# A change to a kernel

A Trainium2 kernel in Tile. Each change is traced through the code before it is run; then its result is given, and at the end why.

## The inputs

From the reference program:

~~~python
D_MODEL = 1024
BATCH = 1
SEQ = 2048
DEPTH = 1
D_MIX = 2 * D_MODEL
D_MLSTM = D_MIX // 2
NH_MLSTM = 8
DH_MLSTM = D_MLSTM // NH_MLSTM
MLSTM_CHUNK = 128
D_LRU = D_MIX - D_MLSTM
NB_LRU = 8
BS_LRU = D_LRU // NB_LRU
LRU_C = 8.0
CONV_W = 4
N_EXPERTS = 32
N_GROUPS = 8
EXPERTS_PER_GROUP = N_EXPERTS // N_GROUPS
TOP_K = 2
D_FF = D_MODEL // 2
MOE_BLOCK = 128
DEEPNORM_ALPHA = (2 * DEPTH) ** 0.25
DEEPNORM_BETA = (8 * DEPTH) ** -0.25
LN_EPS = 1e-5
N_IN = 4 * D_MLSTM + 2 * NH_MLSTM + 2 * D_LRU
IN_SPLITS = (2 * D_MLSTM, 3 * D_MLSTM, 4 * D_MLSTM, 4 * D_MLSTM + NH_MLSTM,
             4 * D_MLSTM + 2 * NH_MLSTM, 4 * D_MLSTM + 2 * NH_MLSTM + D_LRU)
kernel_name = "hymba_mlstm_rglru_deepnorm_grouped_moe"
~~~

The reference program's inputs, by name, type and shape:

~~~text
x: float32 [1, 2048, 1024]
c: float32 [1, 1024]
w_ada: float32 [1, 1024, 6144]
b_ada: float32 [1, 6144]
w_in: float32 [1, 1024, 6160]
b_in: float32 [1, 6160]
w_conv_m: float32 [1, 4, 2048]
b_conv_m: float32 [1, 2048]
mh_norm_g: float32 [1, 1024]
w_conv_r: float32 [1, 4, 1024]
b_conv_r: float32 [1, 1024]
w_a: float32 [1, 8, 128, 128]
b_a: float32 [1, 1024]
w_x: float32 [1, 8, 128, 128]
b_x: float32 [1, 1024]
lru_lambda: float32 [1, 1024]
lru_norm_g: float32 [1, 1024]
w_out: float32 [1, 2048, 1024]
w_router: float32 [1024, 32]
b_router: float32 [32]
w_gate: float32 [1, 32, 1024, 512]
w_up: float32 [1, 32, 1024, 512]
w_down: float32 [1, 32, 512, 1024]
ln_g: float32 [1, 2, 1024]
ln_b: float32 [1, 2, 1024]
~~~

## The kernel

This version passes the check below. Parts that the changes do not touch are left out, as marked.

~~~python
import math
import concourse.bass as bass
import concourse.tile as tile
from concourse import mybir
from concourse.masks import make_identity
F32 = mybir.dt.float32
F32R = mybir.dt.float32r
I32 = mybir.dt.int32
AF = mybir.ActivationFunctionType
ALU = mybir.AluOpType
PSUM = bass.MemoryType.PSUM
DRAM = bass.MemoryType.DRAM
P = 128
D = 1024
S = 2048
KD = D // P
NT = S // P
CH = 512
NCHUNK = S // CH
JC = CH // P
NH = 8
EPS = 1e-5
ALPHA = 2.0 ** 0.25
NE = 32
DFF = 512
BIG = 1e30
LROW = S // P * NE
# ... lines 28 to 37 left out
    def at(self, d, f):
        self.pieces.setdefault(self.n + d, []).append(f)
# ... lines 40 to 52 left out
def mixer_phase(tc, A, cn, ps, slots, y_dram, rows_dram, dec_dram, mods_dram, early):
    nc = tc.nc
    ident = cn["ident"]
# ... lines 56 to 63 left out
    with es:
        kp = es.enter_context(tc.tile_pool(name="kp", bufs=1, reuse_waits="tile"))
        sp = es.enter_context(tc.tile_pool(name="sp", bufs=4, reuse_waits="tile"))
        xp = es.enter_context(tc.tile_pool(name="xp", bufs=4, reuse_waits="tile"))
        tp = es.enter_context(tc.tile_pool(name="tp", bufs=1, reuse_waits="tile"))
        right = es.enter_context(contextlib.ExitStack())
        up = right.enter_context(tc.tile_pool(name="up", bufs=2, side="right", reuse_waits="tile"))
        wp = right.enter_context(tc.tile_pool(name="wp", bufs=5, side="right", reuse_waits="tile"))
        top = es.enter_context(contextlib.ExitStack())
        lp = top.enter_context(tc.tile_pool(name="lp", bufs=1, reuse_waits="tile"))
        rp = top.enter_context(tc.tile_pool(name="rp", bufs=2, reuse_waits="tile"))
        def mm(*a, **k):
            tc.keep_in_program_order(nc.tensor.matmul(*a, **k))
        def tpose(o, i, idn=ident):
            tc.keep_in_program_order(nc.tensor.transpose(o, i, idn))
        def X(shape=(P, D)):
            return xp.tile(list(shape), F32, tag="x", name="x")
        def T(tag, bufs=1, shape=(P, CH), dt=F32):
            pool = lp if tag in ("wab", "xc", "g", "l1", "l2", "l3", "l4", "l5") else tp
            return pool.tile(list(shape), dt, tag=tag, name=tag, bufs=bufs)
# ... lines 84 to 86 left out
            return ps.tile([P, CH], F32, tag="tr", name="tr", bufs=2)
# ... lines 88 to 110 left out
        def stats(x, keep=lambda op: op):
# ... lines 112 to 120 left out
        def stats_s(x, step, s=None):
# ... lines 122 to 136 left out
        def norm(x, s, keep=lambda op: op):
# ... lines 138 to 175 left out
        def log1p_exp_neg_abs(x, z, p, w, keep=lambda op: op):
# ... lines 177 to 245 left out
        LRU, HEAD = (4112, 5136), (0, 1024, 2048, 3072)
        order = [(LRU, 0), (LRU, 1), (HEAD, 0)] + [u for n in range(1, NH - 1) for u in ((HEAD, n), (LRU, n + 1))]
# ... lines 248 to 251 left out
        def raw_w(i):
            raw = rp.tile([P, KD, P], F32, tag="raw", name="raw")
            return raw, nc.sync.dma_start(raw, w_in[:, seq[i]:seq[i] + P].rearrange("(k p) n -> p k n", p=P))
        def split_w(i, raw, keep=lambda op: op, eng=nc.vector):
            wh = wp.tile([P, KD, P], F32R, tag="wh", name="wh")
            wl = wp.tile([P, KD, P], F32R, tag="wl", name="wl")
            keep(nc.scalar.activation(wh, raw, AF.Copy))
            keep(eng.tensor_sub(wl, raw, wh.bitcast(F32)))
            wq[i] = (wh, wl)
            wstate["next"] += 1
            wstate["free"] -= 1
        def load_w():
            while wstate["free"] > 0 and wstate["next"] < len(seq):
                split_w(wstate["next"], raw_w(wstate["next"])[0])
        def passes(wh, wl, uh, ul):
            return ((wh, ul), (wh, uh), (wl, uh)) if wl else ((wh, ul), (wh, uh))
        def proj(wh, wl, c, m=P):
            p = done.pop((id(wh), c), None)
# ... lines 270 to 272 left out
            ab = passes(wh, wl, *uT[c])
            for k in range(KD):
                for n, (a, b) in enumerate(ab):
                    mm(p[:m], a[:, k, :], b[:, k, :], start=(k + n == 0), stop=(k == KD - 1 and n == len(ab) - 1))
                if k in (1, 3, 5):
                    slots.within((k + 1) // 2)
# ... lines 279 to 286 stand in the diff
                slots.end()
        def gates(c):
            p = proj(ifw, None, c, 104)
            ift = T("kw", 1)[0:104]
            nc.scalar.activation(ift, p[0:104], AF.Identity, bias=bif)
            cc_ = colsC[c % 2]
            r = {}
            def g1():
                t = ptr().rearrange("p (j n) -> p j n", n=P)
                for j in range(JC):
                    tpose(t[:, j, 0:104], ift[:, j * P:(j + 1) * P], ident[:104, :104])
# ... lines 298 to 306 left out
            def g2():
                pb = ptr()[:, 480:480 + JC * NH].rearrange("p (j n) -> p j n", n=NH)
                mm(pb, tri, r["lf"], start=True, stop=True)
                ab = sp.tile([P, JC, 40], F32, tag="ab", name="ab", bufs=1)
# ... lines 311 to 314 left out
            def g3():
# ... lines 316 to 324 left out
                for j in range(JC):
# ... lines 326 to 328 left out
                    nxt = mp[:, j + 1:j + 2] if j < JC - 1 else gcar
# ... lines 330 to 368 left out
        def head(h, c, W):
# ... lines 370 to 448 left out
            def p3():
                for pr in range(JC // 2):
                    nm_ = ps.tile([P, 2, 130], F32, tag="pair", name="pair", bufs=2)
                    for jj in range(2):
                        j = 2 * pr + jj
                        js = slice(j * P, (j + 1) * P)
                        first = (c == 0 and j == 0)
# ... lines 456 to 481 left out
            at(0, p1)
            at(0.5 if last else 1, p2)
            at(1 if last else 2, p3)
            at(2 if last else 4, p4)
            end_slot()
        def lru(b, c, W):
# ... lines 488 to 491 left out
            xc = conv(xx, w(0), w(1), w(2), w(3), colB[:, 64 + b:65 + b], "xc")
# ... lines 493 to 495 left out
            g = T("g", 2)
            nc.scalar.activation(g, p, AF.Identity, bias=colB[:, 40 + b:41 + b])
            g2 = T("l4", 1)
            nc.scalar.activation(g2, g, AF.Square)
            nc.gpsimd.tensor_scalar(g2, g2, GC1, GC0, ALU.mult, ALU.add)
            nc.vector.tensor_mul(g2, g2, g)
# ... lines 502 to 507 stand in the diff
                nc.sync.dma_start(raw[:, 1, :], A["w_x"][0, b])
                wh, wl = (T("wab", 2, (P, 2, P), F32R) for _ in range(2))
                nc.scalar.activation(wh, raw, AF.Copy)
                nc.gpsimd.tensor_sub(wl, raw, wh.bitcast(F32))
# ... lines 512 to 525 stand in the diff
                nc.scalar.activation(thi, pi_, AF.Tanh, scale=0.5, bias=hbg[:, 8 + b:9 + b])
                t = T("l3", 1)
                nc.scalar.activation(t, thr, AF.Tanh, scale=sp2[:, b:b + 1], bias=sp2[:, b:b + 1])
                nc.scalar.activation(thr, thr, AF.Exp, scale=sp4[:, b:b + 1], bias=sp4[:, b:b + 1])
                nc.vector.scalar_tensor_tensor(t, thr, 1.0, t, ALU.add, ALU.mult)
# ... lines 531 to 533 left out
                nc.vector.scalar_tensor_tensor(thi, thi, 1.0, xc, ALU.add, ALU.mult)
# ... lines 535 to 538 left out
            hn = T("hn", 1)
            def q2():
                t1 = ptr()
                for j in range(JC):
                    tpose(t1[:, j * P:(j + 1) * P], g[:, j * P:(j + 1) * P])
# ... lines 544 to 549 left out
                                     bc(ss[:, :, None], [P, JC, P]))
            def q3():
                t2 = ptr()
                for j in range(JC):
                    tpose(t2[:, j * P:(j + 1) * P], hn[:, j * P:(j + 1) * P])
# ... lines 555 to 561 stand in the diff
            acc = X()
            was = {}
            def load(k):
                if k < KD:
                    was[k] = X()
                    nc.sync.dma_start(was[k], A["w_ada"][0, k * P:(k + 1) * P, (2 + i) * D:(3 + i) * D])
            def step(k):
                load(k + 2)
                wa = was.pop(k)
                if k == 0:
                    op = nc.vector.tensor_scalar(acc, wa, cc[:, 0:1], None, ALU.mult)
                else:
                    op = nc.vector.scalar_tensor_tensor(acc, wa, cc[:, k:k + 1], acc, ALU.mult, ALU.add)
                tc.keep_in_program_order(op)
            def row():
                row = X()[0:1]
                nc.sync.dma_start(row, A["b_ada"][:, (2 + i) * D:(3 + i) * D])
                for q in range(2):
                    p = pacc()
                    mm(p[0:1], ones[:, 0:1], acc[:, q * CH:(q + 1) * CH], start=True, stop=True)
                    nc.vector.tensor_add(row[:, q * CH:(q + 1) * CH], row[:, q * CH:(q + 1) * CH], p[0:1])
# ... lines 583 to 592 left out
        def load_ada(g):
            wa = up.tile([P, KD, CH], F32, tag="uh" if g % 2 else "ul", name="wa")
            for k in range(KD):
                src = A["w_ada"][0, k * P:(k + 1) * P, 0:2 * D].rearrange("p (s n) -> p s n", s=2)
# ... lines 597 to 599 left out
        def ada_sums(g, wa):
            a = T("cvq", 2)
            def step(k):
                if k == 0:
                    pin(nc.vector.tensor_scalar(a, wa[:, k, :], cc[:, k:k + 1], None, ALU.mult))
                else:
                    pin(nc.vector.scalar_tensor_tensor(a, wa[:, k, :], cc[:, k:k + 1], a, ALU.mult, ALU.add))
            return a, [lambda k=k: step(k) for k in range(KD)]
        def ada_cols(g, a):
# ... lines 609 to 613 left out
            ks = slice(2 * g, 2 * g + 2)
# ... lines 615 to 617 left out
        def parts(c, ks, todo):
            uh, ul = uT[c]
            for (wh, wl), m, p in todo:
                for k in ks:
                    ab = passes(wh, wl, uh, ul)
# ... lines 623 to 633 left out
        raws = [raw_pinned(0), raw_pinned(1)]
# ... lines 635 to 658 left out
        first = [((ifw, None), 104, bank("sc", 1))] + [(wq[i], P, bank("acc", 3)) for i in range(2)]
# ... lines 660 to 666 left out
        raws = [raw_pinned(2), raw_pinned(3)]
# ... lines 668 to 714 left out
        for (wh, _), _, p in first + second:
# ... lines 716 to 735 left out
        for half in range(2):
# ... lines 737 to 790 left out
def out_phase(tc, A, cn, ps, slots, y_dram, mods_dram, z_dram, u2_dram, lists, ring):
    nc = tc.nc
    ident, ones, tri, expm, gcol = (cn[k] for k in ("ident", "ones", "tri", "mhalf", "gcol"))
    from contextlib import ExitStack
    with ExitStack() as es:
        woh = [None] * 16
        wol = [None] * 16
        def pool(name, bufs=1, side=None):
            return es.enter_context(tc.tile_pool(name=name, bufs=bufs, side=side, reuse_waits="tile"))
# ... lines 800 to 809 left out
        def mm(*a, **k):
            tc.keep_in_program_order(nc.tensor.matmul(*a, **k))
        def tpose(o, i, idn=ident):
            tc.keep_in_program_order(nc.tensor.transpose(o, i, idn))
        order = list(range(15, -1, -1))
# ... lines 815 to 868 left out
        raws = {order[0]: load_wo(order[0], X0)}
        with ExitStack() as first:
            yq = first.enter_context(tc.tile_pool(name="yq", bufs=1, reuse_waits="tile"))
# ... lines 872 to 901 left out
        tp = pool("tp2", 2)
        sp = pool("sp2", 2)
# ... lines 904 to 911 left out
        for nm, src in (("g1", mods_dram[0:1]), ("lg", A["ln_g"][0, 0:1]), ("lb", A["ln_b"][0, 0:1]),
                        ("sc2", mods_dram[2:3]), ("sh2", mods_dram[1:2])):
            rowt[nm] = kp.tile([P, D], F32, name="row_" + nm)
            nc.sync.dma_start(rowt[nm], src.to_broadcast([P, D]))
        for m, h, lo in late:
# ... lines 917 to 926 left out
        nc.gpsimd.iota(it8, pattern=[[1, 8]], base=-OFF, channel_multiplier=0, allow_small_or_imprecise_dtypes=True)
        nc.gpsimd.iota(it32, pattern=[[1, NE]], base=-OFF, channel_multiplier=0, allow_small_or_imprecise_dtypes=True)
        macc = kp.tile([P, NE], F32, name="macc")
        nc.gpsimd.memset(macc, OFF / NE - 1.0 / P)
        src = kp.tile([P, NT, 2, 2], F32, name="src")
# ... lines 932 to 959 left out
            nc.vector.scalar_tensor_tensor(x, x, mv[:, 0:1], rowt["lg"], ALU.subtract, ALU.mult)
            nc.vector.scalar_tensor_tensor(x, x, rs, rowt["lb"], ALU.mult, ALU.add)
# ... lines 962 to 976 left out
                pt = ps.tile([P, CH], F32, tag="tr", name="tr", bufs=2)
# ... lines 978 to 982 left out
        def route2(t, r):
            pr = ps.tile([P, 2, 130], F32, tag="pair", name="rt", bufs=2).rearrange("p a b -> p (a b)")
            aff = sp.tile([P, NE], F32, tag="aff", name="aff")
            def part(k):
# ... lines 987 to 991 left out
        def route3(t, r):
# ... lines 993 to 998 left out
            hi = sp.tile([P, 16], F32, tag="hi", name="hi")
            lo = sp.tile([P, 16], F32, tag="lo", name="lo")
            nc.vector.tensor_max(hi, v[:, :, 0], v[:, :, 1])
            nc.vector.tensor_tensor(lo, v[:, :, 0], v[:, :, 1], ALU.min)
            h2 = hi.rearrange("p (g a) -> p g a", a=2)
# ... lines 1004 to 1012 left out
            def first(vals, n, it, tag, m=None, op=ALU.is_equal):
# ... lines 1014 to 1024 left out
            places = sp.tile([P, 2], F32, tag="places", name="places")
            o1 = first(sel, NE, it32, "1", places[:, 0:1])
            nc.vector.scalar_tensor_tensor(sel, o1, -3.0 * BIG, sel, ALU.mult, ALU.add)
            o2 = first(sel, NE, it32, "2", places[:, 1:2])
            M = sp.tile([P, NE], F32, tag="M", name="M")
            nc.vector.tensor_add(M, o1, o2)
            r["M"], r["o"], r["i"] = M, (o1, o2), places
            gt = sp.tile([P, 2], F32, tag="gt", name="gt")
            tmp = sp.tile([P, NE], F32, tag="tmp", name="tmp")
# ... lines 1034 to 1038 left out
            nc.vector.tensor_scalar(src[:, t, :, 1], gt, den, None, ALU.mult)
        def route4(t, r):
            rk = r["pr"][:, 192:192 + NE]
            mm(rk, tri, r["M"], start=True, stop=False)
            mm(rk, ones, macc, start=False, stop=True)
            q = sp.tile([P, 2], F32, tag="q", name="q")
            for j, o in enumerate(r["o"]):
                tmp = sp.tile([P, NE], F32, tag="tmp", name="tmp")
                nc.vector.scalar_tensor_tensor(tmp, rk, 1.0, o, ALU.mult, ALU.mult, accum_out=q[:, j:j + 1])
# ... lines 1048 to 1060 stand in the diff
                    in_=src[:, t, j, :], in_offset=None)
        for ls in lists:
            nc.sync.dma_start(ls.rearrange("(p f) c -> p (f c)", p=P), zero)
        nc.sync.dma_start(z_dram[S:S + P, :], zero)
        for t in range(NT):
            if t + 1 < NT:
# ... lines 1067 to 1069 left out
        pc = ps.tile([P, 2, 130], F32, tag="pair", name="rt", bufs=2).rearrange("p a b -> p (a b)")
        mm(pc[:, 0:NE], ones, macc, start=True, stop=True)
        nc.vector.tensor_scalar(cn["cnt"], pc[:, 0:NE], 1.0 - OFF * P / NE, None, ALU.add)
def moe_phase(tc, A, cn, u2_dram, lists, z_dram, mods_dram, out, nstat=4):
    nc = tc.nc
    ident, cnt = cn["ident"], cn["cnt"]
    SPL, LATE = 15, 9
    RAW, AHEAD = 39 - 2 * SPL, SPL - 12
    NZ = 6
    order = [4 * (i % 8) + i // 8 for i in range(NE)]
    from contextlib import ExitStack
    with ExitStack() as es:
        tp = es.enter_context(tc.tile_pool(name="tp3", bufs=1, reuse_waits="tile"))
        sp = es.enter_context(tc.tile_pool(name="sp3", bufs=1, reuse_waits="tile"))
        wp = es.enter_context(tc.tile_pool(name="wp3", bufs=SPL, reuse_waits="tile"))
        ps = es.enter_context(tc.tile_pool(name="ps3", bufs=3, space=PSUM, reuse_waits="tile"))
        keep = tc.keep_in_program_order
        def mm(*a, **k):
            keep(nc.tensor.matmul(*a, **k))
        def tpose(o, i, idn=ident):
            keep(nc.tensor.transpose(o, i, idn))
        def copy(o, i, scale=1.0):
# ... lines 1092 to 1105 stand in the diff
                    op = queue.dma_start(t.rearrange("p (k f) -> p k f", f=DFF), src.rearrange("(k p) f -> p k f", p=P))
                else:
# ... lines 1108 to 1165 stand in the diff
                for k in range(4):
                    kk = 4 * q + k
                    tpose(pt[:, k * P:(k + 1) * P], xg[:, kk * P:(kk + 1) * P])
                pts[q] = pt.rearrange("p (k t) -> p k t", t=P)
            def out(q):
# ... lines 1171 to 1177 stand in the diff
            step(1)
            out(0)
# ... lines 1180 to 1192 stand in the diff
                keep(nc.vector.tensor_mul(th[:, qs[q]], th[:, qs[q]], pu[q][:, 0:DFF // 2]))
            def hid_t(q):
                for k in range(qs[q].start, qs[q].stop, P):
                    tpose(pth[:, k:k + P], th[:, k:k + P])
# ... lines 1197 to 1203 stand in the diff
                        mm(pd[n], a[:, ks], b[:, n * CH:(n + 1) * CH], start=(k == 0 and b is dh and a is hh),
                           stop=(k == 3 and a is hl))
            th = tp.tile([P, DFF], F32, tag="th", name="th")
            hh = tp.tile([P, DFF], F32R, tag="hh", name="hh")
            hl = tp.tile([P, DFF], F32R, tag="hl", name="hl")
            if first:
                high(e, *range(AHEAD, 9))
                low(e, *range(AHEAD, 8))
            tags = (("gu", 2), ("gu", 2), ("gui", 1)) if first else (("gui", 1), ("tr", 3), ("tr", 3))
            pg, *pu = (lambda: [ps.tile([P, CH], F32, tag=t, name="pgu", bufs=n) for t, n in tags])()
            for ks in (range(4), range(4, KD)):
                for n in range(3):
                    ffn(pg, 0, slice(0, DFF), n, ks)
            keep(nc.scalar.activation(th, pg, AF.Silu))
            if first:
                high(e, 9, 10, 11)
                low(e, *range(8, LATE))
            for q, n in ((0, 0), (0, 1), (1, 0), (0, 2)):
                ffn(pu[q], 4, qs[q], n)
            hid(0)
            if first:
                low(e, LATE)
            pth = ps.tile([P, CH], F32, tag="tr", name="tr", bufs=3)
# ... lines 1227 to 1232 left out
            if nxt:
                nxt, step, out = turn(nxt)
                step(0)
            pd = [ps.tile([P, CH], F32, tag="pd", name="pd", bufs=2) for _ in range(2)]
            down(0)
            hid_t(1)
            if nxt:
                step(1)
                out(0)
            if first:
                low(e, *range(LATE + 2, 12))
                high(e + 1, 0)
            if nxt:
                out(1)
            for k in range(1, 4):
                down(k)
            if first:
                low(e + 1, 0)
                for k in range(1, AHEAD):
                    high(e + 1, k)
                    low(e + 1, k)
            yo = tp.tile([P, D], F32, tag="yo" if first else "yoi", name="yo")
            for n in range(2):
                ns = slice(n * CH, (n + 1) * CH)
                if first and e + 1 < NE:
                    copy(yo[:, ns], pd[n], scale=gate)
# ... lines 1259 to 1292 stand in the diff
            pd = [ps.tile([P, CH], F32, tag="pd", name="pd", bufs=2) for _ in range(2)]
            def hid_t(q):
                pt = ps.tile([P, CH], F32, tag="tr", name="tr", bufs=3)
# ... lines 1296 to 1327 stand in the diff
                keep(nc.gpsimd.tensor_mul(yo, yo, g2row[0:yo.shape[0]]))
            return yo, row
        def scatter(yo, row, to, **k):
            keep(nc.gpsimd.indirect_dma_start(out=to, out_offset=bass.IndirectOffsetOnAxis(ap=row, axis=0),
# ... lines 1332 to 1341 stand in the diff
            st = sp.tile([P, 16], F32, tag="st", name="st")[0:n]
            mv, rs = st[:, 12:14], st[:, 14:15]
            for i in range(2):
                ns = slice(i * CH, (i + 1) * CH)
                nc.vector.tensor_add(x[:, ns], x[:, ns], z[0:n, ns])
                nc.vector.bn_stats(st[:, 6 * i:6 * i + 6], x[:, ns])
# ... lines 1348 to 1350 left out
            nc.vector.scalar_tensor_tensor(x, x, mv[:, 0:1], lg[0:n], ALU.subtract, ALU.mult)
            nc.vector.scalar_tensor_tensor(x, x, rs, lb[0:n], ALU.mult, ALU.add)
            return x, row
        def stats_z(x, keep=lambda op: op):
            st = sp.tile([P, 3], F32, tag="sz", name="sz", bufs=4)
            nmu, ss, rs = (st[:, i:i + 1] for i in range(3))
            nc.scalar.activation(junk, x, AF.Copy, scale=-1.0 / D, accum_out=nmu)
            nc.scalar.activation(junk, x, AF.Square, bias=nmu, accum_out=ss)
            keep(nc.vector.tensor_scalar(rs, ss, 1.0 / D, EPS, ALU.mult, ALU.add))
            keep(nc.gpsimd.tensor_tensor(rs, rs, cn["mhalf"][:, 0:1], ALU.pow))
            return nmu, rs
        def norm_z(t, x, st, keep=lambda op: op):
            nmu, rs = st
# ... lines 1364 to 1389 stand in the diff
                    with tc.If(n > (b + 1) * P):
                        if b + 1 < nstat:
                            more(i, n, b + 1, f2, xs, put)
                        else:
                            nb = nc.values_load(nblk[0:1, e:e + 1], min_val=0, max_val=S // P)
# ... lines 1395 to 1422 stand in the diff
            norm_z(t, xz[t], stats_z(xz[t]))
        def rest():
            nxt = stats_z(xz[NZ], keep)
            for t in range(NZ, NT):
                cur, nxt = nxt, stats_z(xz[t + 1], keep) if t + 1 < NT else None
                norm_z(t, xz[t], cur, keep)
            scatter(*fin, out)
        def put(o, beside=lambda: None):
            r = finish(o, gather_z(o[1]))
# ... lines 1432 to 1438 stand in the diff
def program(tc, A, out):
    from contextlib import ExitStack
    with ExitStack() as es:
        cp = es.enter_context(tc.tile_pool(name="cp", bufs=1, reuse_waits="tile"))
        dp = es.enter_context(tc.tile_pool(name="dp", bufs=1, space=DRAM))
        cn = consts(tc, cp)
        y_dram = [dp.tile([16, P, CH], F32, name=f"y_dram{c}") for c in range(NCHUNK)]
        rows_dram = dp.tile([2, NH, S], F32, name="rows_dram")
        dec_dram = dp.tile([NCHUNK, NH, JC], F32, name="dec_dram")
        mods_dram = dp.tile([4, D], F32, name="mods_dram")
        z_dram = dp.tile([S + P, D], F32, name="z_dram")
        u2_dram = dp.tile([S, D], F32, name="u2_dram")
        lists = [dp.tile([P * LROW, 2], F32, name=f"list{j}") for j in range(2)]
        with tc.tile_pool(name="ps", bufs=1, space=PSUM, reuse_waits="tile") as ps:
            slots = Slots()
            ring = []
            outs = out_phase(tc, A, cn, ps, slots, y_dram, mods_dram, z_dram, u2_dram, lists, ring)
            def early(X):
                ring.append(X)
                next(outs)
            mixer = mixer_phase(tc, A, cn, ps, slots, y_dram, rows_dram, dec_dram, mods_dram, early)
            for step in (mixer, outs, mixer, outs):
                next(step, None)
        moe_phase(tc, A, cn, u2_dram, lists, z_dram, mods_dram, out)
def consts(tc, cp):
    nc = tc.nc
    cn = {}
    ident = cp.tile([P, P], F32, name="ident")
# ... lines 1467 to 1471 left out
    nc.gpsimd.affine_select(mask, mask, pattern=[[1, P]], compare_op=ALU.is_ge, fill=BIG, base=0,
                            channel_multiplier=-1)
    tri = cp.tile([P, P], F32, name="tri")
    nc.gpsimd.affine_select(tri, ones, pattern=[[1, P]], compare_op=ALU.is_ge, fill=0.0, base=0,
                            channel_multiplier=-1)
# ... lines 1477 to 1482 left out
    cn["cnt"] = cp.tile([P, NE], I32, name="cnt")
    cn.update(ident=ident, ones=ones, mask=mask, mhalf=mhalf, tiny=tiny)
# ... lines 1485 to 1488 left out
def kernel(**inputs):
# ... lines 1490 to 1493 left out
    arrays, A = {}, {}
    for name in _INS:
        a = np.ascontiguousarray(inputs[name])
        arrays[f"in_{name}_dram"] = a
        A[name] = nc.dram_tensor(f"in_{name}_dram", a.shape, mybir.dt.from_np(a.dtype), kind="ExternalInput").ap()
# ... lines 1499 to 1503 left out
~~~

## The check

Each version is built for the chip and then run in the instruction-level simulator with its race detector on. The run must end, and the outputs must be finite and agree with the reference within bounds. A version can fail by a data race, a semaphore race, a deadlock, NaN or inf, wrong values, a read of memory that it has not written, or a refusal by the build. The simulator fills memory that was never written with NaN and refuses most reads of bytes that still belong to an earlier tile. Tile gives a tile its slot at its first write; tiles of one tag take their slots in the order in which the code first writes them, while other ready work may be reordered; a deadlock over slots is found when the kernel is built.

## Change 1, to the kernel above

~~~diff
--- before.py
+++ after.py
@@ -279,8 +279,8 @@
             return p
         done = {}
         beforehand = [False]
-        when = {0: (0.25, 1.5, 3, 5), (0, 0): (0.25, 1, 2.75, 4), (1, 0): (1.25, 2, 4, 5.5),
-                1: (1, 3.25, 4.75, 7), (0, 1): (0.25, 1.5, 4, 5.5), (1, 1): (0.25, 1.5, 4, 6)}
+        when = {0: (0.25, 1.5, 3, 5), (0, 0): (1, 2.75, 4), (1, 0): (2, 4, 5.5),
+                1: (1, 3.25, 4.75, 7), (0, 1): (1.5, 4, 5.5), (1, 1): (1.5, 4, 6)}
         at = slots.at
         def end_slot():
             if not beforehand[0]:
@@ -502,6 +502,11 @@
             nc.scalar.activation(g2, g2, AF.Tanh)
             nc.vector.scalar_tensor_tensor(g, g2, 1.0, g, ALU.add, ALU.mult)
             r = {}
+            def whole():
+                w = T("wab", 2, (P, 2, P))
+                nc.sync.dma_start(w[:, 0, :], A["w_a"][0, b])
+                nc.sync.dma_start(w[:, 1, :], A["w_x"][0, b])
+                r["ab"] = ((w, xc),)
             def q0():
                 raw = rp.tile([P, KD, P], F32, tag="raw", name="raw")[:, 0:2, :]
                 nc.sync.dma_start(raw[:, 0, :], A["w_a"][0, b])
@@ -512,14 +517,13 @@
                 xh, xl = T("l4", 1, dt=F32R), T("l5", 1, dt=F32R)
                 nc.scalar.activation(xh, xc, AF.Copy)
                 nc.vector.tensor_sub(xl, xc, xh.bitcast(F32))
-                r["w"], r["x"] = (wh, wl), (xh, xl)
+                r["ab"] = (wh, xh), (wl, xh), (wh, xl)
             def q1():
-                (wh, wl), (xh, xl) = r["w"], r["x"]
                 pr_, pi_ = pacc(), pacc()
+                n = len(r["ab"])
                 for i, p_ in enumerate((pr_, pi_)):
-                    mm(p_, wh[:, i, :], xh, start=True, stop=False)
-                    mm(p_, wl[:, i, :], xh, start=False, stop=False)
-                    mm(p_, wh[:, i, :], xl, start=False, stop=True)
+                    for k, (w, x) in enumerate(r["ab"]):
+                        mm(p_, w[:, i, :], x, start=(k == 0), stop=(k == n - 1))
                 thr = T("l1", 1)
                 nc.scalar.activation(thr, pr_, AF.Tanh, scale=0.5, bias=hbg[:, b:b + 1])
                 thi = T("l2", 1)
@@ -555,7 +559,12 @@
                 y = T("y", 2)
                 nc.scalar.activation(y, t2, AF.Copy)
                 nc.sync.dma_start(y_dram[c][8 + b], y)
-            for d, f in zip(when.pop((b, c), (0.25, 1.5, 4.5, 6.5)), (q0, q1, q2, q3)):
+            *first, q1_, q2_, q3_ = when.pop((b, c), (0.5, 2.25, 5.25, 7.25))
+            if first:
+                at(first[0], q0)
+            else:
+                whole()
+            for d, f in (q1_, q1), (q2_, q2), (q3_, q3):
                 at(d, f)
             end_slot()
         def ada_part(i):
@@ -1048,13 +1057,15 @@
             nc.vector.tensor_add(macc, macc, r["M"])
             qi = sp.tile([P, 2], I32, tag="qi", name="qi")
             nc.vector.tensor_copy(qi, q)
-            nc.vector.tensor_scalar(qi, qi, P - 1, None, ALU.bitwise_and)
-            lo = sp.tile([P, 2], F32, tag="qlo", name="qlo")
-            nc.vector.tensor_copy(lo, qi)
+            lo = sp.tile([P, 2], I32, tag="qlo", name="qlo")
+            nc.vector.tensor_scalar(lo, qi, P - 1, None, ALU.bitwise_and)
+            nc.vector.tensor_scalar(qi, qi, 7, 5, ALU.arith_shift_right, ALU.arith_shift_left)
+            nc.vector.tensor_scalar(q, lo, P // 2, 1.0 - P, ALU.is_ge, ALU.mult)
+            nc.vector.scalar_tensor_tensor(q, lo, 2.0, q, ALU.mult, ALU.add)
+            nc.vector.tensor_sub(src[:, t, :, 0], src[:, t, :, 0], q)
+            nc.vector.tensor_add(r["i"], r["i"], qi)
             ri = sp.tile([P, 2], I32, tag="ri", name="ri")
-            nc.vector.scalar_tensor_tensor(q, q, NE / P, r["i"], ALU.mult, ALU.add)
-            nc.vector.scalar_tensor_tensor(ri, lo, LROW - NE / P, q, ALU.mult, ALU.add)
-            nc.vector.tensor_sub(src[:, t, :, 0], src[:, t, :, 0], lo)
+            nc.vector.scalar_tensor_tensor(ri, q, float(LROW), r["i"], ALU.mult, ALU.add)
             for j in range(2):
                 nc.gpsimd.indirect_dma_start(
                     out=lists[j], out_offset=bass.IndirectOffsetOnAxis(ap=ri[:, j:j + 1], axis=0),
@@ -1092,14 +1103,14 @@
             keep(nc.scalar.activation(o, i, AF.Copy, scale=scale))
         def sub(o, a, b):
             keep(nc.vector.tensor_sub(o, a, b))
-        raws = {}
-        ws = {}
-        nload = [0]
-        def load(upto, queue=nc.sync):
-            while nload[0] < min(upto, 12 * NE):
-                e, i = divmod(nload[0], 12)
+        def places(tag, n, dt):
+            return [wp.tile([P, D], dt, tag=f"{tag}{i}", name=f"{tag}{i}", bufs=1) for i in range(n)]
+        raws, whs, wls = places("raw", RAW, F32), places("wh", SPL, F32R), places("wl", SPL, F32R)
+        def load(j, queue=nc.sync):
+            if j < 12 * NE:
+                e, i = divmod(j, 12)
                 e = order[e]
-                t = wp.tile([P, D], F32, tag="raw", name="raw", bufs=RAW)
+                t = raws[j % RAW]
                 if i < 8:
                     k = i % 4
                     src = A["w_up" if i >= 4 else "w_gate"][0, e, 256 * k:256 * (k + 1), :]
@@ -1108,58 +1119,64 @@
                     op = queue.dma_start(t, A["w_down"][0, e, P * (i - 8):P * (i - 7), :])
                 if queue is nc.gpsimd:
                     keep(op)
-                raws[nload[0]] = t
-                nload[0] += 1
+        def ws(j):
+            return whs[j % SPL], wls[j % SPL]
         def high(e, *ks):
-            if e < NE:
-                for i in ks:
-                    i += 12 * e
-                    h = wp.tile([P, D], F32R, tag="wh", name="wh", bufs=SPL)
-                    copy(h, raws[i])
-                    ws[i] = [h]
+            for j in (12 * e + k for k in ks if e < NE):
+                copy(ws(j)[0], raws[j % RAW])
         def low(e, *ks):
-            if e < NE:
-                for i in ks:
-                    i += 12 * e
-                    lo = wp.tile([P, D], F32R, tag="wl", name="wl", bufs=SPL)
-                    sub(lo, raws.pop(i), ws[i][0].bitcast(F32))
-                    ws[i].append(lo)
-                    load(i + 1 + RAW)
+            for j in (12 * e + k for k in ks if e < NE):
+                h, lo = ws(j)
+                sub(lo, raws[j % RAW], h.bitcast(F32))
+                load(j + RAW)
         g2row = tp.tile([P, D], F32, name="g2row")
         nc.scalar.dma_start(g2row, mods_dram[3:4].to_broadcast([P, D]))
         NB = nstat * NE
-        spare = sp.tile([P, 1], F32, name="spare")
-        nc.gpsimd.iota(spare, pattern=[[0, 1]], base=S, channel_multiplier=1, allow_small_or_imprecise_dtypes=True)
+        H = P // 2
+        spare = sp.tile([P, 2], F32, name="spare")
+        for i in range(2):
+            nc.gpsimd.iota(spare[:, i:i + 1], pattern=[[0, 1]], base=S, channel_multiplier=i + 1,
+                           allow_small_or_imprecise_dtypes=True)
+        def sums(src, m, n, into):
+            ls = [into] + [tp.tile([P, D], F32, tag="yoi", name="l1")[0:m, 0:2 * n].rearrange("p (n c) -> p n c", c=2)]
+            for j in range(2):
+                nc.sync.dma_start(ls[j], src(j))
+            nc.vector.tensor_add(into, *ls)
         def entries(src, n, tag):
-            ls = []
-            for j in range(2):
-                l = sp.tile([P, n, 2], F32, tag=f"l{j}" + tag, name=f"l{j}")
-                nc.sync.dma_start(l, src(j))
-                ls.append(l)
-            nc.vector.tensor_add(ls[0], ls[0], ls[1])
+            l = sp.tile([P, n, 2], F32, tag="l" + tag, name="l")
+            sums(src, P, n, l)
             rows = sp.tile([P, 2, n], I32, tag="rows" + tag, name="rows")
-            nc.vector.tensor_scalar(rows[:, 1, :], ls[0][:, :, 0], spare, None, ALU.add)
+            nc.vector.tensor_scalar(rows[:, 1, :], l[:, :, 0], spare[:, 0:1], None, ALU.add)
             keep(nc.vector.tensor_scalar(rows[:, 0, :], rows[:, 1, :], S - 1, None, ALU.bitwise_and))
-            return rows, ls[0][:, :, 1]
+            return rows, l[:, :, 1]
         nblk = sp.tile([P, NE], I32, name="nblk", bufs=1)
         nc.vector.tensor_scalar(nblk, cnt, P - 1, None, ALU.add)
         nc.vector.tensor_scalar(nblk, nblk, 7, None, ALU.arith_shift_right)
         lv = [ls.rearrange("(p f) c -> p f c", p=P) for ls in lists]
         rows_b, gate_b = entries(lambda j: lv[j][:, 0:NB, :], NB, "")
+        lh = [ls.rearrange("(p f) c -> p f c", p=H) for ls in lists]
+        half = tp.tile([P, D], F32, tag="xgi", name="half", bufs=2)[0:H, 0:2 * NB].rearrange("p (n c) -> p n c", c=2)
+        sums(lambda j: lh[j][:, 0:NB, :], H, NB, half)
+        rows_h = sp.tile([H, NB], I32, name="rows_h")
+        gate_h = sp.tile([H, NB], F32, name="gate_h")
+        nc.vector.tensor_scalar(rows_h, half[:, :, 0], spare[0:H, 1:2], None, ALU.add)
+        nc.vector.tensor_copy(gate_h, half[:, :, 1])
         def gather(row, xg, src=u2_dram):
             keep(nc.gpsimd.indirect_dma_start(out=xg, out_offset=None, in_=src,
                                               in_offset=bass.IndirectOffsetOnAxis(ap=row, axis=0)))
             return xg
         def fetch(e, b, xg, v=""):
             i = b * NE + e
-            return (gate_b[:, i:i + 1], rows_b[:, 1, i:i + 1]), gather(rows_b[:, 0, i:i + 1], xg), v
+            return (gate_b[:, i:i + 1], rows_b[:, 1, i:i + 1], i), gather(rows_b[:, 0, i:i + 1], xg), v
         def fetch_at(i, xg):
             rows, gate = entries(lambda j: lv[j][:, bass.ds(i, 1), :], 1, "d")
-            return (gate, rows[:, 1, :]), gather(rows[:, 0, :], xg), "i"
+            return (gate, rows[:, 1, :], None), gather(rows[:, 0, :], xg), "i"
+        xg_first = tp.tile([P, D], F32, name="xg_first")
+        x_first = tp.tile([P, KD, 2, P], F32R, name="x_first")
         def turn(f):
             at, xg, v = f
-            xh = tp.tile([P, KD, P], F32R, tag="xh" + v, name="xh", bufs=1)
-            xl = tp.tile([P, KD, P], F32R, tag="xl" + v, name="xl", bufs=1)
+            x = tp.tile([P, KD, 2, P], F32R, tag="x" + v, name="x", bufs=1) if v else x_first
+            xh, xl = x[:, :, 0, :], x[:, :, 1, :]
             pts = {}
             def step(q):
                 pt = ps.tile([P, CH], F32, tag="tr", name="tr", bufs=3)
@@ -1171,7 +1188,7 @@
                 k4 = slice(4 * q, 4 * q + 4)
                 copy(xh[:, k4, :], pts[q])
                 sub(xl[:, k4, :], pts[q], xh[:, k4, :].bitcast(F32))
-            return (at, xh, xl), step, out
+            return (at, x), step, out
         def turned(f):
             t, step, out = turn(f)
             step(0)
@@ -1180,13 +1197,14 @@
             out(1)
             return t
         def block(e, f, nxt=None, first=False):
-            (gate, row), xh, xl = f
+            (gate, row, _), x = f
+            xh, xl = x[:, :, 0, :], x[:, :, 1, :]
             qs = slice(0, DFF // 2), slice(DFF // 2, DFF)
             parts = (xh, 0), (xl, 0), (xh, 1)
             def ffn(pp, i0, c, n, ks=range(KD)):
                 a, b = parts[n]
                 for k in ks:
-                    w = ws[12 * e + i0 + k // 2][b]
+                    w = ws(12 * e + i0 + k // 2)[b]
                     mm(pp[:, 0:c.stop - c.start], a[:, k, :], w[:, (k % 2) * DFF + c.start:(k % 2) * DFF + c.stop],
                        start=(n == 0 and k == 0), stop=(n == 2 and k == KD - 1))
             def hid(q):
@@ -1197,7 +1215,7 @@
                 copy(hh[:, qs[q]], pth[:, qs[q]])
                 sub(hl[:, qs[q]], pth[:, qs[q]], hh[:, qs[q]].bitcast(F32))
             def down(k):
-                dh, dl = ws[12 * e + 8 + k]
+                dh, dl = ws(12 * e + 8 + k)
                 ks = slice(k * P, (k + 1) * P)
                 for a, b in ((hh, dh), (hh, dl), (hl, dh)):
                     for n in range(2):
@@ -1259,34 +1277,34 @@
                 else:
                     keep(nc.vector.scalar_tensor_tensor(yo[:, ns], pd[n], gate, g2row[:, ns], ALU.mult, ALU.mult))
             return nxt, (yo, row, first and e + 1 < NE)
-        def narrow(e, f):
-            (gate, row), xg, v = f
-            H = P // 2
-            lo, hi = slice(0, H), slice(H, P)
-            x2 = tp.tile([P, KD, P], F32R, tag="xh" + v, name="x2", bufs=1)
-            part = tp.tile([P, D], F32, tag="xl" + v, name="part", bufs=1)[lo]
+        lo, hi = slice(0, H), slice(H, P)
+        def beside(o, pt):
+            copy(o[:, :, lo], pt)
+            sub(o[:, :, hi], pt, o[:, :, lo].bitcast(F32))
+        def fold(o, pp, w):
+            copy(w, pp[hi])
+            keep(nc.vector.tensor_add(o, pp[lo], w))
+        def narrow(e, f, nxt=None, first=False):
+            (_, _, i), x = f
+            gate, row = gate_h[:, i:i + 1], rows_h[:, i:i + 1]
+            x2 = x.rearrange("p k s t -> p k (s t)")[:, :, 0:2 * P:2]
+            yo = tp.tile([P, D], F32, tag="yo" if first else "yoi", name="yo")[lo]
+            part = yo
+            if first:
+                part = tp.tile([P, 2 * D], F32, tag="xi", name="part", bufs=1)[lo]
             gate2 = sp.tile([P, 1], F32, tag="gate2", name="gate2")
-            copy(gate2[hi], gate[lo])
-            def split(o, pt):
-                copy(o[:, :, lo], pt)
-                sub(o[:, :, hi], pt, o[:, :, lo].bitcast(F32))
-            for k4 in (slice(0, 4), slice(4, 8)):
-                pt = ps.tile([P, CH], F32, tag="tr", name="tr", bufs=3)[:, 0:4 * H]
-                for k in range(4):
-                    kk = k4.start + k
-                    tpose(pt[:, k * H:(k + 1) * H], xg[lo, kk * P:(kk + 1) * P], ident[lo, lo])
-                split(x2[:, k4, :], pt.rearrange("p (k t) -> p k t", t=H))
+            copy(gate2[hi], gate)
+            if first:
+                high(e, *range(AHEAD, 9))
+                low(e, *range(AHEAD, 8))
             def ffn(pp, i0, c, mid=None):
                 for k in range(KD):
                     if mid and k == 4:
                         mid()
                     for b in range(2):
-                        w = ws[12 * e + i0 + k // 2][b]
+                        w = ws(12 * e + i0 + k // 2)[b]
                         mm(pp[:, 0:c.stop - c.start], x2[:, k, :], w[:, (k % 2) * DFF + c.start:(k % 2) * DFF + c.stop],
                            start=(k + b == 0), stop=(k + b == KD))
-            def fold(o, pp, w):
-                copy(w, pp[hi])
-                keep(nc.vector.tensor_add(o, pp[lo], w))
             th = tp.tile([P, DFF], F32, tag="th", name="th")[lo]
             h2 = tp.tile([P, 4, P], F32R, tag="hh", name="h2")
             cs = slice(0, DFF // 2), slice(DFF // 2, DFF)
@@ -1296,32 +1314,63 @@
                 for k in range(2):
                     c = (2 * q + k) * P
                     tpose(pt[:, k * H:(k + 1) * H], th[:, c:c + P], ident[lo, lo])
-                split(h2[:, 2 * q:2 * q + 2, :], pt[:, 0:P].rearrange("p (k t) -> p k t", t=H))
+                beside(h2[:, 2 * q:2 * q + 2, :], pt[:, 0:P].rearrange("p (k t) -> p k t", t=H))
             def down(k):
                 for b in range(2):
                     for n in range(2):
-                        mm(pd[n], h2[:, k, :], ws[12 * e + 8 + k][b][:, n * CH:(n + 1) * CH],
+                        mm(pd[n], h2[:, k, :], ws(12 * e + 8 + k)[b][:, n * CH:(n + 1) * CH],
                            start=(k + b == 0), stop=(k + b == 4))
-            for q, c in enumerate(cs):
-                pg = ps.tile([P, CH], F32, tag="gui", name="pg", bufs=1)
-                pu = ps.tile([P, CH], F32, tag="tr", name="pu", bufs=3)
-                ffn(pg, 0, c)
-                fold(th[:, c], pg[:, 0:DFF // 2], part[:, c])
-                keep(nc.scalar.activation(th[:, c], th[:, c], AF.Silu))
-                ffn(pu, 4, c, (lambda: hid_t(0)) if q else None)
+            def up_half(q, pu):
+                c = cs[q]
                 fold(part[:, c], pu[:, 0:DFF // 2], part[:, DFF + c.start:DFF + c.stop])
                 keep(nc.vector.tensor_mul(th[:, c], th[:, c], part[:, c]))
-            down(0)
-            hid_t(1)
-            down(1)
-            down(2)
-            down(3)
-            yo = tp.tile([P, D], F32, tag="yoi", name="yo")[lo]
+            if first:
+                pg = ps.tile([P, CH], F32, tag="gu", name="pg", bufs=2)
+                pu = [ps.tile([P, CH], F32, tag=t, name="pu", bufs=n) for t, n in (("gu", 2), ("gui", 1))]
+                ffn(pg, 0, slice(0, DFF))
+                fold(th, pg, part[:, 0:DFF])
+                keep(nc.scalar.activation(th, th, AF.Silu))
+                high(e, 9, 10, 11)
+                low(e, 8, 9)
+                ffn(pu[0], 4, cs[0])
+                up_half(0, pu[0])
+                nxt, step, out = turn(nxt)
+                step(0)
+                low(e, 10)
+                ffn(pu[1], 4, cs[1], lambda: hid_t(0))
+                up_half(1, pu[1])
+                step(1)
+                out(0)
+                low(e, 11)
+                high(e + 1, 0)
+                down(0)
+                hid_t(1)
+                out(1)
+                down(1)
+                down(2)
+                low(e + 1, 0)
+                down(3)
+                for k in range(1, AHEAD):
+                    high(e + 1, k)
+                    low(e + 1, k)
+            else:
+                for q, c in enumerate(cs):
+                    pg = ps.tile([P, CH], F32, tag="gui", name="pg", bufs=1)
+                    pu = ps.tile([P, CH], F32, tag="tr", name="pu", bufs=3)
+                    ffn(pg, 0, c)
+                    fold(th[:, c], pg[:, 0:DFF // 2], part[:, c])
+                    keep(nc.scalar.activation(th[:, c], th[:, c], AF.Silu))
+                    ffn(pu, 4, c, (lambda: hid_t(0)) if q else None)
+                    up_half(q, pu)
+                down(0)
+                hid_t(1)
+                for k in range(1, 4):
+                    down(k)
             for n in range(2):
                 ns = slice(n * CH, (n + 1) * CH)
                 copy(part[:, ns], pd[n][hi], scale=gate2[hi])
-                keep(nc.vector.scalar_tensor_tensor(yo[:, ns], pd[n][lo], gate[lo], part[:, ns], ALU.mult, ALU.add))
-            return yo, row[lo], True
+                keep(nc.vector.scalar_tensor_tensor(yo[:, ns], pd[n][lo], gate, part[:, ns], ALU.mult, ALU.add))
+            return nxt, (yo, row, True)
         def scaled(o):
             yo, row, scale = o
             if scale:
@@ -1332,10 +1381,10 @@
                                               in_=yo, in_offset=None, **k))
         def store(o):
             scatter(*scaled(o), z_dram, compute_op=ALU.add)
-        def rows_tile(v=""):
-            return tp.tile([P, D], F32, tag="xg" + v, name="xg", bufs=2 if v else 1)
+        def rows_tile():
+            return tp.tile([P, D], F32, tag="xgi", name="xg", bufs=2)
         def gather_z(row):
-            return gather(row, rows_tile("i")[0:row.shape[0]], z_dram)
+            return gather(row, rows_tile()[0:row.shape[0]], z_dram)
         def finish(o, z):
             x, row = scaled(o)
             n = x.shape[0]
@@ -1364,26 +1413,26 @@
             keep(nc.vector.scalar_tensor_tensor(x, x, nmu, lg, ALU.add, ALU.mult))
             keep(nc.vector.scalar_tensor_tensor(x, x, rs, lb, ALU.mult, ALU.add))
             nc.sync.dma_start(out[t * P:(t + 1) * P, :], x)
-        load(4)
+        for j in range(4):
+            load(j)
         high(0, *range(AHEAD))
-        cur = fetch(order[0], 0, rows_tile())
-        load(RAW, nc.gpsimd)
+        cur = fetch(order[0], 0, xg_first)
+        for j in range(4, RAW):
+            load(j, nc.gpsimd)
         low(0, *range(AHEAD))
         cur = turned(cur)
-        nxt = fetch(order[1], 0, rows_tile())
+        nxt = fetch(order[1], 0, xg_first)
         for i in range(NE - 1):
             e = order[i]
-            cur, o = block(i, cur, nxt, first=True)
             n = nc.values_load(cnt[0:1, e:e + 1], min_val=0, max_val=S)
-            xn = rows_tile() if i + 2 < NE else None
-            def both():
-                f = fetch(order[i + 2], 0, xn) if i + 2 < NE else None
+            def both(o):
+                f = fetch(order[i + 2], 0, xg_first) if i + 2 < NE else None
                 store(o)
                 return f
             def more(i, n, b, f, xs, put, beside=lambda: None):
                 e = order[i]
+                t = turned(f)
                 with tc.If(n > b * P + P // 2) as wide:
-                    t = turned(f)
                     if b + 1 < nstat:
                         f2 = fetch(e, b + 1, xs, "i")
                     put(block(i, t)[1], beside)
@@ -1395,28 +1444,34 @@
                             with tc.For_i(nstat, nb, 1) as b:
                                 put(block(i, turned(fetch_at(b * NE + e, xs)))[1])
                 with wide.Else():
-                    put(narrow(i, f), beside)
-            with tc.If(n > P) as cmp:
-                xs = rows_tile("i")
-                f = fetch(e, 1, xs, "i")
-                nxt = both()
-                more(i, n, 1, f, xs, lambda o, beside=None: store(o))
-            with cmp.Else():
-                both()
+                    put(narrow(i, t)[1], beside)
+            with tc.If(n > H) as small:
+                then, o = block(i, cur, nxt, first=True)
+                with tc.If(n > P) as cmp:
+                    xs = rows_tile()
+                    f = fetch(e, 1, xs, "i")
+                    following = both(o)
+                    more(i, n, 1, f, xs, lambda o, beside=None: store(o))
+                with cmp.Else():
+                    both(o)
+            with small.Else():
+                both(narrow(i, cur, nxt, first=True)[1])
+            cur, nxt = then, following
         i, e = NE - 1, order[NE - 1]
-        junk = rows_tile()
+        junk = xg_first
         z = gather_z(cur[0][1])
-        def room(tag, name):
-            return wp.tile([P, D], F32, tag=tag, name=name, bufs=RAW if tag == "raw" else SPL)
-        lg, lb = room("wh", "lg"), room("wl", "lb")
-        xz = [room(t, "xz") for t in ("wh", "wl", "wh", "wl")]
+        def room(tag, q, name="xz"):
+            i = (12 * NE + q) % (RAW if tag == "raw" else SPL)
+            return wp.tile([P, D], F32, tag=f"{tag}{i}", name=name, bufs=1)
+        lg, lb = room("wh", 0, "lg"), room("wl", 0, "lb")
+        xz = [room(t, q) for q in (1, 2) for t in ("wh", "wl")]
         nc.scalar.dma_start(lg, A["ln_g"][0, 1:2].to_broadcast([P, D]))
         nc.scalar.dma_start(lb, A["ln_b"][0, 1:2].to_broadcast([P, D]))
         _, o = block(i, cur, first=True)
         n = nc.values_load(cnt[0:1, e:e + 1], min_val=0, max_val=S)
         fin = finish(o, z)
-        xz += [room("raw", "xz") for t in range(RAW)]
-        xz += [room(t, "xz") for t in ("wh", "wl", "wh")]
+        xz += [room("raw", q) for q in range(RAW)]
+        xz += [room(t, q) for t, q in (("wh", 3), ("wl", 3), ("wh", 4))]
         for t in range(NT):
             keep(nc.sync.dma_start(xz[t], z_dram[t * P:(t + 1) * P, :]))
         for t in range(NZ):
@@ -1432,7 +1487,7 @@
             beside()
             scatter(*r, out)
         with tc.If(n > P) as cmp:
-            xs = rows_tile("i")
+            xs = rows_tile()
             more(i, n, 1, fetch(e, 1, xs, "i"), xs, put, rest)
         with cmp.Else():
             rest()
~~~

### Trace

1. Hunks in order.
 - `when`, `whole`, `q0`, `q1`: RG-LRU gate weights, tag "wab" (2 slots), PSUM from `pacc()`; later slot offsets.
 - `route4`: place-to-list-row arithmetic on `q`, `qi`, `lo`, `ri`, `src`.
 - `places`, `load`, `high`, `low`, `ws`: the rotating raw/wh/wl tags become fixed tiles, 9 + 15 + 15.
 - `sums`, `entries`, `half`, `rows_h`, `gate_h`, `spare` (2 columns): lists read at 128 and at 64 partitions; scratch in "yoi" and "xgi".
 - `xg_first`, `x_first`, `turn`: one tile of [P, KD, 2, P]; tag "xi" (bufs=1) for later blocks.
 - `narrow`: takes turned tiles, gains a `first` form; `beside` and `fold` hoisted.
 - Driver: `If(n > H)` round the first block; `turned(f)` moved ahead of `If ... as wide` in `more`; `room` renamed by index.

2. Does `whole` give `q1` what it reads? The 3-tuples of `when` leave `first` empty, so `whole()` runs and sets `r["ab"] = ((w, xc),)`. Then n=1, start and stop are both true. Both operands are F32, weights [128,128], moving [128,512], one bank. With 4-tuples `first=[0.5]`, `q0` sets three pairs, giving start at k=0 and stop at k=2. Both setters are placed before `q1`. Both shapes of "wab" take 1024 bytes per partition. The unit schedule and `Slots` are left out, so slot pressure from the later offsets cannot be counted; no printed line shows a cycle there.

3. Is the list permutation consistent? With rank = 128b + lo, q carries rank plus 128·OFF/32 = 4·OFF. The earlier mask by 127 needs that offset to be a multiple of 128. `(qi >> 7) << 5` is then 32b + OFF, and `r["i"]` is e − OFF, so the sum is 32b + e. The new q is 2·lo for lo < 64, and 2·lo − 127 above: lo=0 gives 0, 63 gives 126, 64 gives 1, 127 gives 127. This is a bijection. `ri` = q·512 + 32b + e agrees with the "(p f)" view, and `src` loses q while `spare[:, 0]` adds S + p. Both shifts are integer operations on an I32 tile. The row numbers agree.

4. Does the 64-partition view match? Partition p' covers list rows 2p' and 2p'+1. Its first NB=128 of 1024 entries are those of row 2p', that is place lo = p'. `channel_multiplier=i + 1` gives S + 2p' in `spare[0:H, 1:2]`, which cancels q. Empty entries fall on rows S to S+126, inside `z_dram`. In `narrow`, `[:, :, 0:2 * P:2]` takes the even columns of the high half and then of the low half: 64 + 64, in place order. The values match.

5. Can fixed weight tiles be overwritten too early? For expert e, j = 12e..12e+11, and three ahead reach 12e+14: fifteen consecutive indices, all distinct modulo 15. `low(j)` reads `raws[j % 9]` before `load(j + 9)` refills it. Narrow's sequence 3..7, 8, 9, 10, 11, then e+1: 0, 1, 2 covers each j once. `high(e, 9, 10, 11)` needs raws loaded by `low` of 0..2, which ran during the previous expert. These close on access order to the same tile.

6. Last expert: j = 372..383 modulo 15 is 12, 13, 14, 0..8. `room("wh", 0)` has i = 384 % 15 = 9, and q up to 4 reaches 13. Indices 12 and 13 do belong to j = 372 and 373. Those two (q=3, 4) are written only in the `xz` loads after the last `block`, yet `more(i, ...)` for that expert still reads `ws(12 * e)`. The tiles requested by `room` under "wh12", "wl12", "wh13" are new tiles in bufs=1 tags, so their first writes need the old tiles released.

7. Correcting the modulus: 372 = 24·15 + 12, and 384 = 25·15 + 9, so the overlap is real for q=3: (384+3) % 15 = 12. The last expert's `more` reads `ws(372)` = index 12 after `xz[t]` is written in `for t in range(NT)`. The removed code had the same rotation: 15 tiles per tag, where tile 387 would take 372's slot. There its first write waits for 372's release; whether the DMAs, held by `keep` on sync, move past the later If cannot be told from the printed lines of the scheduler. In the removed code the room order was also wh ×3 then wh ×2, so the count is equal. This suspicion stays open but is not new to the change.

8. Tag "xi" in `more`. `t = turned(f)` now stands before `with tc.If(n > b * P + P // 2) as wide`. For b=1, `turn` takes `tp.tile([P, KD, 2, P], ..., tag="x" + v, bufs=1)`, so t1 has the only slot of "xi". Inside the If body: `block(i, t)` reads t1, then under `If(n > (b + 1) * P)` the call `more(i, n, b + 1, f2, ...)` runs `turned(f2)`, whose first `copy(xh...)` first-writes t2 in the same tag.

9. When is t1 released? Its accessors include `narrow(i, t)` in `wide.Else()`, traced after the whole If body. A tile's release depends on all of its accessors. t2's first write, inside the If body, therefore waits for a release that follows the Else. The Else follows the If and cannot be interleaved with it, as each such block is one unit. t2 waits for t1, and t1 waits for code behind t2: a cycle.

10. Could an exclusive branch lift it? The old code had `t = turned(f)` inside the If, with only `block` reading it; its Else read `f`, whose rows lay in the single tile `xs`, rewritten in place. The driver's first blocks avoid the pattern through the fixed `x_first`. "xi" has no such fixed tile. The nesting is built for b=1, 2, 3, and at b=3 the `For_i` body asks for a further "xi" tile, so the pattern arises at build whatever the counts are.

11. Remaining: `narrow(first=True)` writes `x_first` by `out(0)` only after `ffn(pu[1])` has read it. PSUM tags gu 2 + gui 1 + tr 3 + pd 2 make 8 banks. `part` in "xi" is 8 KiB, equal to x. In-place `yo`/`part` is elementwise. These hold.

12. Weighing: the arithmetic and weight rotation hold; the `room` overlap is inherited. The lifetime of t across `wide` and its Else, with one "xi" slot, is certain at build for every expert. The forecast is a slot deadlock found when the kernel is built; the remaining doubt is whether the builder releases a tile separately in each branch.

Verdict before the run: it deadlocks (chance of passing: 24 in 100).

### Result

The version deadlocked.

~~~text
DeadlockException: Deadlock detected!
Tile x_17171 (needed by I-17170, BassTileConditionalBlock from kernel.py::1439) is waiting for a slot of tag 'xi' of pool 'tp3' (bufs=1); all of that tag's slots are held by x_17029.
If the tiles on a line above must be live at the same time, raise bufs= for their tag or give some of them another tag.
  line 1555, in kernel: with tile.TileContext(nc) as tc:
~~~

## Trying a fix

Steps 8 and 9 name the fault: `x_17029` is `t`, kept for `wide.Else()`, while `x_17171` belongs to the nested block at 1439. Each branch needs its own `turned(f)`. Step 7's doubt is a like cycle: `room` index 12 belongs to the last expert; indices 10 and 11 free earlier.

~~~diff
--- before.py
+++ after.py
@@ -1432,6 +1432,6 @@
             def more(i, n, b, f, xs, put, beside=lambda: None):
                 e = order[i]
-                t = turned(f)
                 with tc.If(n > b * P + P // 2) as wide:
+                    t = turned(f)
                     if b + 1 < nstat:
                         f2 = fetch(e, b + 1, xs, "i")
@@ -1445,5 +1445,5 @@
                                 put(block(i, turned(fetch_at(b * NE + e, xs)))[1])
                 with wide.Else():
-                    put(narrow(i, t)[1], beside)
+                    put(narrow(i, turned(f))[1], beside)
             with tc.If(n > H) as small:
                 then, o = block(i, cur, nxt, first=True)
@@ -1472,5 +1472,5 @@
         fin = finish(o, z)
         xz += [room("raw", q) for q in range(RAW)]
-        xz += [room(t, q) for t, q in (("wh", 3), ("wl", 3), ("wh", 4))]
+        xz += [room(t, q) for t, q in (("wh", 1), ("wl", 1), ("wh", 2))]
         for t in range(NT):
             keep(nc.sync.dma_start(xz[t], z_dram[t * P:(t + 1) * P, :]))
~~~

`t` now ends with `block`, before the nested If asks for "xi"; the Else turns `xs` itself, as the old `narrow` read it. `xz[13]` to `xz[15]` wait for `xz[0]` to `xz[2]`, which the `NZ` loop normalises before the last If. No space is added. The remaining risk is the extra nesting under `small`, or wrong values never yet reached by a run; a pass is more likely than not. Chance of passing: 69 in 100.

The patched version passed the check.

The patch cures the fault: the build now orders the program and the check passes (the patched version was not run on a chip). It gives up the turn shared by both branches, and the last three `xz` loads wait for `norm_z`, as before the change. The `room` hunk was not run alone, so its "like cycle" is unproven. A turn in each branch is one cure, not a need as the try has it: one fixed tile for later blocks, rewritten in place as `xs` is, would also ask for no new slot (not run).

## Why change 1 failed

A slot is released only after all accessors of its tile, and a conditional is scheduled as one unit; a tile first written above an If and read in its Else therefore keeps its slot through the whole If. The rule rests on Tile's release after all accessors and on the message. Before the change the turn stood inside the If, last read by `block` ahead of the nested request, and the Else took the block's rows from `xs`, one tile rewritten in place, and requested its own `x2` and `part`.

On a chip. The build stops while the instructions are being ordered, so no program exists and nothing reaches a chip.

The trace in hindsight. The forecast was right. Steps 8 and 9 decided it; the result settles step 12's doubt: the builder gives no separate release per branch here. Step 6 holds: 372 % 15 is 12 and 373 % 15 is 13, the indices of `room` for q=3 and 4. Step 7 is false in "tile 387 would take 372's slot", "its first write waits for 372's release" and "not new to the change", and step 12 in "the `room` overlap is inherited": a rotating tag hands out any freed slot, and `norm_z` frees those of `xz[0]` to `xz[2]` before the last If. The fixed tags tie q=3 and 4 to tiles that `more` still reads inside that If, where `rest` also reads the new ones. The overlap at q=3 and 4 was not run to a result. Steps 2, 3 and 7 lean on left-out lines.

To carry over. When a tile requested above a `tc.If` is read in its Else, check whether the If body requests the same tag again: the slot is held until after the Else, so `bufs` must cover all tiles of the tag that are held at once.
